# Staging of the block-closing generators in the seven-product feed-forward section

A Trainium2 kernel in Tile, reviewed for correctness before it was run.

## The reference

~~~python
import jax, jax.numpy as jnp
from jax import lax
import numpy as np
D_MODEL = 2048
BATCH = 1
SEQ = 512
DEPTH = 1
GRID_W = 64
CTX_LEN = 256
FOURIER_GROUPS = 4
FOURIER_GROUP_W = 128
FOURIER_W = FOURIER_GROUPS * FOURIER_GROUP_W
MLA_HEADS = 8
Q_RANK = 512
KV_RANK = 256
QK_NOPE = 128
QK_ROPE = 64
QK_HEAD = QK_NOPE + QK_ROPE
V_HEAD = 128
ROPE_THETA = 10000.0
AXIS_PAIRS = QK_ROPE // 4
Q_BLOCK = 128
CONV_W = 512
CONV_K = 3
N_BRANCH = 3
D_FF = ((8 * D_MODEL // 3 + 255) // 256) * 256
N_MOD = 6
RMS_EPS = 1e-6
OFF_F = 0
OFF_CQ = OFF_F + FOURIER_W
OFF_CKV = OFF_CQ + Q_RANK
OFF_KR = OFF_CKV + KV_RANK
OFF_CX = OFF_KR + QK_ROPE
OFF_CB = OFF_CX + CONV_W
OFF_CC = OFF_CB + CONV_W
OFF_G = OFF_CC + CONV_W
N_IN = OFF_G + N_BRANCH * D_MODEL
kernel_name = "hybrid_fourier_mla_shortconv_dit"
def rms_norm(x, gain):
    xf = x.astype(jnp.float32)
    y = xf * lax.rsqrt(jnp.mean(jnp.square(xf), axis=-1, keepdims=True) + RMS_EPS)
    return (y * gain.astype(jnp.float32)).astype(x.dtype)
def modulate(h, shift, scale):
    return h * (1.0 + scale) + shift
def axial_rope_tables(rows, dtype):
    row = jnp.repeat(jnp.arange(rows), GRID_W)
    col = jnp.tile(jnp.arange(GRID_W), rows)
    inv_freq = ROPE_THETA ** (-jnp.arange(AXIS_PAIRS, dtype=jnp.float32) / AXIS_PAIRS)
    ang = jnp.concatenate([row[:, None] * inv_freq, col[:, None] * inv_freq], axis=-1)
    return jnp.cos(ang)[:, None, :].astype(dtype), jnp.sin(ang)[:, None, :].astype(dtype)
def apply_rope(x, cos, sin):
    x1, x2 = x[..., : QK_ROPE // 2], x[..., QK_ROPE // 2:]
    return jnp.concatenate([x1 * cos - x2 * sin, x1 * sin + x2 * cos], axis=-1)
def rope_tail(x, rope):
    if rope is None:
        return x
    cos, sin = rope
    return jnp.concatenate([x[..., :QK_NOPE], apply_rope(x[..., QK_NOPE:], cos, sin)], axis=-1)
def mla_queries(p_cq, lw, rope):
    B, T, _ = p_cq.shape
    cq = rms_norm(p_cq, lw["q_a_norm"])
    q = (cq @ lw["w_uq"]).reshape(B, T, MLA_HEADS, QK_HEAD)
    q = rms_norm(q, lw["q_norm"])
    return rope_tail(q, rope)
def mla_keys_values(p_ckv, p_kr, lw, rope):
    B, T, _ = p_ckv.shape
    ckv = rms_norm(p_ckv, lw["kv_a_norm"])
    kv = (ckv @ lw["w_ukv"]).reshape(B, T, MLA_HEADS, QK_NOPE + V_HEAD)
    k_nope, v = kv[..., :QK_NOPE], kv[..., QK_NOPE:]
    k_rope = jnp.broadcast_to(p_kr[:, :, None, :], (B, T, MLA_HEADS, QK_ROPE))
    k = rms_norm(jnp.concatenate([k_nope, k_rope], axis=-1), lw["k_norm"])
    return rope_tail(k, rope), v
def attention(q, k, v):
    B, T, H, Dh = q.shape
    nb = T // Q_BLOCK
    scale = QK_HEAD ** -0.5
    qb = q.reshape(B, nb, Q_BLOCK, H, Dh).transpose(1, 0, 2, 3, 4)
    def one_block(q_blk):
        s = jnp.einsum("bqhd,bkhd->bhqk", q_blk, k).astype(jnp.float32) * scale
        pr = jax.nn.softmax(s, axis=-1).astype(v.dtype)
        return jnp.einsum("bhqk,bkhd->bqhd", pr, v)
    out = lax.map(one_block, qb)
    return out.transpose(1, 0, 2, 3, 4).reshape(B, T, H * V_HEAD)
def fourier_mix(pf):
    B, T, _ = pf.shape
    f = pf.astype(jnp.float32).reshape(B, T, FOURIER_GROUPS, FOURIER_GROUP_W)
    f = jnp.fft.fft2(f, axes=(1, 3), norm="ortho").real
    return f.reshape(B, T, FOURIER_W).astype(pf.dtype)
def short_conv_mix(px, pb, pc, conv_w):
    u = pc * px
    up = jnp.pad(u, ((0, 0), (1, 1), (0, 0)))
    y = up[:, :-2] * conv_w[0] + up[:, 1:-1] * conv_w[1] + up[:, 2:] * conv_w[2]
    return pb * y
def merge_branches(p, attn, lw):
    B, T, _ = p.shape
    y_f = fourier_mix(p[..., OFF_F:OFF_CQ]) @ lw["w_f_out"]
    y_m = attn @ lw["w_mla_out"]
    y_c = short_conv_mix(p[..., OFF_CX:OFF_CB], p[..., OFF_CB:OFF_CC], p[..., OFF_CC:OFF_G],
                         lw["conv_w"]) @ lw["w_conv_out"]
    g = jax.nn.sigmoid(p[..., OFF_G:] + lw["b_gate"]).reshape(B, T, N_BRANCH, D_MODEL)
    merged = g[..., 0, :] * y_f + g[..., 1, :] * y_m + g[..., 2, :] * y_c
    return merged @ lw["w_out"]
def latent_mixer(p, rope, k_ctx, v_ctx, lw):
    q = mla_queries(p[..., OFF_CQ:OFF_CKV], lw, rope)
    k, v = mla_keys_values(p[..., OFF_CKV:OFF_KR], p[..., OFF_KR:OFF_CX], lw, rope)
    attn = attention(q, jnp.concatenate([k_ctx, k], axis=1), jnp.concatenate([v_ctx, v], axis=1))
    return merge_branches(p, attn, lw)
def context_mixer(pc, k_ctx, v_ctx, lw):
    q = mla_queries(pc[..., OFF_CQ:OFF_CKV], lw, None)
    return merge_branches(pc, attention(q, k_ctx, v_ctx), lw)
def swiglu(h, lw):
    return (jax.nn.silu(h @ lw["w_ffn_gate"]) * (h @ lw["w_ffn_up"])) @ lw["w_ffn_down"]
def setup_inputs(seed: int = 0) -> dict:
    key = jax.random.key(seed)
    ks = jax.random.split(key, 24)
    L, D = DEPTH, D_MODEL
    def nrm(k, shape):
        return jax.random.normal(k, shape, jnp.float32)
    def w(k, shape, fan_in, gain=1.0):
        return (gain * fan_in ** -0.5) * nrm(k, shape)
    def g(k, shape):
        return 1.0 + 0.01 * nrm(k, shape)
    def b(k, shape):
        return 0.02 * nrm(k, shape)
    return {
        "x": nrm(ks[0], (BATCH, SEQ, D)),
        "c": nrm(ks[1], (BATCH, D)),
        "ctx": nrm(ks[2], (BATCH, CTX_LEN, D)),
        "c_ctx": nrm(ks[3], (D,)),
        "w_ada": w(ks[4], (L, D, N_MOD * D), D, 0.5),
        "b_ada": b(ks[5], (L, N_MOD * D)),
        "norm_mix": g(ks[6], (L, D)),
        "norm_ffn": g(ks[7], (L, D)),
        "w_in": w(ks[8], (L, D, N_IN), D),
        "b_gate": b(ks[9], (L, N_BRANCH * D)),
        "q_a_norm": g(ks[10], (L, Q_RANK)),
        "kv_a_norm": g(ks[11], (L, KV_RANK)),
        "w_uq": w(ks[12], (L, Q_RANK, MLA_HEADS * QK_HEAD), Q_RANK),
        "w_ukv": w(ks[13], (L, KV_RANK, MLA_HEADS * (QK_NOPE + V_HEAD)), KV_RANK),
        "q_norm": g(ks[14], (L, QK_HEAD)),
        "k_norm": g(ks[15], (L, QK_HEAD)),
        "w_f_out": w(ks[16], (L, FOURIER_W, D), FOURIER_W),
        "w_mla_out": w(ks[17], (L, MLA_HEADS * V_HEAD, D), MLA_HEADS * V_HEAD),
        "conv_w": w(ks[18], (L, CONV_K, CONV_W), CONV_K),
        "w_conv_out": w(ks[19], (L, CONV_W, D), CONV_W),
        "w_out": w(ks[20], (L, D, D), D),
        "w_ffn_gate": w(ks[21], (L, D, D_FF), D),
        "w_ffn_up": w(ks[22], (L, D, D_FF), D),
        "w_ffn_down": w(ks[23], (L, D_FF, D), D_FF),
    }
def reference(x, c, ctx, c_ctx, w_ada, b_ada, norm_mix, norm_ffn, w_in, b_gate,
              q_a_norm, kv_a_norm, w_uq, w_ukv, q_norm, k_norm,
              w_f_out, w_mla_out, conv_w, w_conv_out, w_out,
              w_ffn_gate, w_ffn_up, w_ffn_down):
    B, S, D = x.shape
    rows = S // GRID_W
    rope = axial_rope_tables(rows, x.dtype)
    ada_lat = jax.nn.silu(c)
    ada_ctx = jax.nn.silu(c_ctx)
    xc = ctx
    for l in range(DEPTH):
        last = l == DEPTH - 1
        lw = {
            "w_in": w_in[l], "b_gate": b_gate[l],
            "q_a_norm": q_a_norm[l], "kv_a_norm": kv_a_norm[l],
            "w_uq": w_uq[l], "w_ukv": w_ukv[l], "q_norm": q_norm[l], "k_norm": k_norm[l],
            "w_f_out": w_f_out[l], "w_mla_out": w_mla_out[l],
            "conv_w": conv_w[l], "w_conv_out": w_conv_out[l], "w_out": w_out[l],
            "w_ffn_gate": w_ffn_gate[l], "w_ffn_up": w_ffn_up[l], "w_ffn_down": w_ffn_down[l],
        }
        mod = (ada_lat @ w_ada[l] + b_ada[l]).reshape(B, N_MOD, 1, D)
        modc = (ada_ctx @ w_ada[l] + b_ada[l]).reshape(N_MOD, D)
        h = modulate(rms_norm(x, norm_mix[l]), mod[:, 0], mod[:, 1])
        hc = modulate(rms_norm(xc, norm_mix[l]), modc[0], modc[1])
        p = h @ lw["w_in"]
        if last:
            pc = hc @ lw["w_in"][:, OFF_CKV:OFF_CX]
            pc_ckv, pc_kr = pc[..., :KV_RANK], pc[..., KV_RANK:]
        else:
            pc = hc @ lw["w_in"]
            pc_ckv, pc_kr = pc[..., OFF_CKV:OFF_KR], pc[..., OFF_KR:OFF_CX]
        k_ctx, v_ctx = mla_keys_values(pc_ckv, pc_kr, lw, None)
        x = x + mod[:, 2] * latent_mixer(p, rope, k_ctx, v_ctx, lw)
        if not last:
            xc = xc + modc[2] * context_mixer(pc, k_ctx, v_ctx, lw)
        h2 = modulate(rms_norm(x, norm_ffn[l]), mod[:, 3], mod[:, 4])
        x = x + mod[:, 5] * swiglu(h2, lw)
        if not last:
            hc2 = modulate(rms_norm(xc, norm_ffn[l]), modc[3], modc[4])
            xc = xc + modc[5] * swiglu(hc2, lw)
    return x
_first_inputs = setup_inputs
def setup_inputs(seed=0):
    import zlib
    import numpy as np
    out = dict(_first_inputs(seed))
    spreads = {}
    factors = {}
    for name, (base, spread) in spreads.items():
        noise = np.random.default_rng([zlib.crc32(name.encode()), seed]).standard_normal(out[name].shape)
        drawn = base * np.exp(spread * noise) if base else spread * noise
        out[name] = __import__('jax').numpy.asarray(drawn.astype(out[name].dtype))
    for name, factor in factors.items():
        out[name] = (out[name] * factor).astype(out[name].dtype)
    return out
_narrow_inputs = setup_inputs
def setup_inputs(seed=0):
    out = dict(_narrow_inputs(seed))
    wider = {'ctx': 11.48,
     'c_ctx': 4.07,
     'norm_mix': 12.0,
     'norm_ffn': 12.0,
     'b_gate': 12.0,
     'q_a_norm': 12.0,
     'kv_a_norm': 12.0,
     'w_uq': 4.99,
     'q_norm': 12.0,
     'k_norm': 12.0}
    for name, times in wider.items():
        mean = out[name].mean()
        out[name] = (mean + times * (out[name] - mean)).astype(out[name].dtype)
    return out
_drawn_inputs = setup_inputs
def setup_inputs(seed=0):
    import zlib
    import numpy as np
    out = dict(_drawn_inputs(seed))
    spreads = {}
    factors = {'ctx': 8.0, 'q_a_norm': 8.0, 'kv_a_norm': 8.0, 'w_uq': 2.958, 'q_norm': 8.0, 'k_norm': 8.0}
    for name, (base, spread) in spreads.items():
        noise = np.random.default_rng([zlib.crc32(name.encode()), seed]).standard_normal(out[name].shape)
        drawn = base * np.exp(spread * noise) if base else spread * noise
        out[name] = __import__('jax').numpy.asarray(drawn.astype(out[name].dtype))
    for name, factor in factors.items():
        out[name] = (out[name] * factor).astype(out[name].dtype)
    return out
~~~

## The kernel before

This version deadlocked:

~~~text
DeadlockException: Deadlock detected!
Tile pfd_26904 (needed by I-26905, InstMatmult from kernel.py::845) is waiting for a slot of tag 'sp' of pool 'ps4' (bufs=2); all of that tag's slots are held by pfd_26539, pfd_26609.
Tile whi_26953 (needed by I-26955, InstTensorCopy from kernel.py::64) is waiting for a slot of tag 'fhi' of pool 'wforms' (bufs=3); all of that tag's slots are held by whi_26766, whi_26820, whi_26885.
Tile raw_26947 (needed by I-26948, InstDMACopy from kernel.py::739) is waiting for a slot of tag 'raw' (without tag= or offset=, a tile's tag is its name) of pool 'wforms' (bufs=2); all of that tag's slots are held by raw_26814, raw_26879.
If the tiles on a line above must be live at the same time, raise bufs= for their tag or give some of them another tag.
  line 954, in kernel: with _tile.TileContext(nc, schedule_with_timeline_sim=True) as tc:
~~~

Parts that the change does not touch are left out, as marked.

~~~python
import math
from contextlib import ExitStack
import concourse.bass as bass
import concourse.tile as tile
from concourse import mybir
from concourse.masks import make_identity
from concourse._compat import with_exitstack
F32 = mybir.dt.float32
F32R = mybir.dt.float32r
BF16 = mybir.dt.bfloat16
AF = mybir.ActivationFunctionType
ALU = mybir.AluOpType
AX = mybir.AxisListType
PS = bass.MemoryType.PSUM
DR = bass.MemoryType.DRAM
P = 128
T = 512
D = 2048
KT = D // P
NCTX = 256
DFF = 5632
H = 8
NOPE = 128
ROPE = 64
KEYS = T + NCTX
OFF_CQ, OFF_CKV, OFF_CX, OFF_CB, OFF_CC, OFF_G = 512, 1024, 1344, 1856, 2368, 2880
EPS = 1e-6
@with_exitstack
def hybrid_block(ctx: ExitStack, tc: tile.TileContext, I, out):
# ... lines 30 to 33 left out
    const = ctx.enter_context(tc.tile_pool(name="const", bufs=1))
    tmp = ctx.enter_context(tc.tile_pool(name="tmp", bufs=3))
    small = ctx.enter_context(tc.tile_pool(name="small", bufs=2))
    ypool = ctx.enter_context(tc.tile_pool(name="ypool", bufs=8))
    dram = ctx.enter_context(tc.tile_pool(name="dram", bufs=1, space=DR))
    padr = ctx.enter_context(tc.tile_pool(name="padr", bufs=1, side="right"))
    for pool, n in ((const, 56), (padr, 56)):
        pad = pool.tile([P, n], F32, name="pad")
        nc.gpsimd.memset(pad, 0.0)
    def t2(name="t2"):
        return tmp.tile([P, 512], F32, tag="t2", name=name)
    def yt(name, dt):
        return ypool.tile([P, 2, 512], dt, tag="yt", name=name)
    def tk(t):
        return slice(t * P, (t + 1) * P)
    def split_load(src, a, n):
        raw = stage.tile([P, a, n], F32, tag="raw", name="raw")
        nc.sync.dma_start(raw, src)
        hi = stage.tile([P, a, n], F32R, tag="whi", name="whi")
        lo = stage.tile([P, a, n], F32R, tag="wlo", name="wlo")
# ... lines 54 to 65 left out
    ident = const.tile([P, P], F32, name="ident")
    make_identity(nc, ident)
    ones = const.tile([P, P], F32, name="ones")
    nc.vector.memset(ones, 1.0)
    mhalf = const.tile([P, 8], F32, name="mhalf")
    nc.vector.memset(mhalf, -0.5)
    cols = const.tile([P, P], F32, name="cols")
    cols2 = const.tile([P, P], F32, name="cols2")
    C_C, C_CC, C_NM, C_NF, C_BG, C_QA, C_KVA, C_QN, C_KN = 0, 16, 32, 48, 64, 112, 116, 118, 119
# ... lines 75 to 77 left out
    silc = const.tile([P, 32], F32, name="silc")
    modc = const.tile([P, 4, 16], F32, name="modc")
    a2 = const.tile([P, 16], F32, name="a2")
    AL = const.tile([P, KT, 2], F32, name="AL")
    SH = const.tile([P, KT, 2], F32, name="SH")
    gqk = const.tile([P, 1], F32, name="gqk")
    st_q = const.tile([P, 4], F32, name="st_q")
    rcq = const.tile([P, 4], F32, name="rcq")
    rcq2 = const.tile([P, 4], F32, name="rcq2")
    st_kv = const.tile([P, 6], F32, name="st_kv")
    rkv = const.tile([P, 6], F32, name="rkv")
    rkv2 = const.tile([P, 6], F32, name="rkv2")
    krss = const.tile([P, 6], F32, name="krss")
    krot = const.tile([P, 6, ROPE], F32, name="krot")
    spx = [dram.tile([P, 2, 512], F32, name=f"spx{i}") for i in range(8)]
    spa = [dram.tile([P, 512], F32, name=f"spa{i}") for i in range(KT)]
    spg = [dram.tile([P, 512], F32, name=f"spg{i}") for i in range(KT)]
    spn = [[dram.tile([P, 2, 512], F32, name=f"spn{c}_{i}") for i in range(8)] for c in range(3)]
    spf = [dram.tile([P, 4, 256], F32, name=f"spf{i}") for i in range(DFF // 256)]
    actx = ExitStack()
    actp = actx.enter_context(tc.tile_pool(name="act1", bufs=16, reuse_waits="tile"))
    stage = actx.enter_context(tc.tile_pool(name="stage1", bufs=3, reuse_waits="tile"))
    sx = ExitStack()
    spool = sx.enter_context(tc.tile_pool(name="spool", bufs=6, reuse_waits="tile"))
    rx = ExitStack()
    rawpool = rx.enter_context(tc.tile_pool(name="rawpool", bufs=5, side="right", reuse_waits="tile"))
    psx = ExitStack()
    psp = psx.enter_context(tc.tile_pool(name="ps0", bufs=5, space=PS, reuse_waits="tile"))
    def bank(tag, name, bufs):
        return psp.tile([P, 512], F32, tag=tag, name=name, bufs=bufs)
    def act(name, dt):
        return actp.tile([P, 2, 512], dt, tag="act", name=name)
    order = ExitStack()
    order.enter_context(tc.manual_schedule(engines={mybir.EngineType.SP}))
    xs = small.tile([P, 4, 2], F32, name="xs", bufs=1)
# ... lines 113 to 121 left out
    def tok_stats(r, half, ss):
        for t, x in enumerate(r):
            junk = tmp.tile([P, 1024], BF16, tag="junk", name="junk", bufs=1)
            nc.scalar.activation(junk, x, AF.Square, accum_out=ss[:, t, half:half + 1])
    xr_ = [load_tok(I["x"][0], 4, 0, xs, lambda: spool.tile([P, 1024], F32, tag="s", name="xtok")),
           load_tok(I["x"][0], 4, 1, xs, lambda: actp.tile([P, 1024], F32, tag="act", name="xtok"))]
# ... lines 128 to 162 left out
    cst = [actp.tile([P, 8, P], F32R, tag="act", name=f"cst{i}") for i in range(2)]
# ... lines 164 to 170 left out
    def bcast_rows(dst, rs, n):
        pt = bank("tp", "ptb", 2)
        for t in range(n):
            dg = small.tile([P, P], F32, tag="dg", name="dg", bufs=2)
# ... lines 175 to 177 left out
    def row_rstd(ss, n, width):
        ms = small.tile([P, 8], F32, tag="ms", name="ms")
        nc.vector.tensor_tensor(ms[:, :n], ss[:, :, 0], ss[:, :, 1], op=add)
        nc.vector.tensor_scalar(ms[:, :n], ms[:, :n], 1.0 / width, EPS, op0=mul, op1=add)
        rs = small.tile([P, 8], F32, tag="rs", name="rs")
        rsq(rs[:, :n], ms[:, :n])
        return rs
    rbc = spool.tile([P, 512], F32, tag="rbc", name="rbc", bufs=1)
# ... lines 186 to 190 left out
    rbc_c = spool.tile([P, NCTX], F32, tag="rbcc", name="rbc_c", bufs=1)
    POOL_UNITS = (0, 2, 4)
# ... lines 193 to 200 left out
    for c in range(8):
        gv = bank("gv", "gv", 1) if c % 2 else bank("ps", "gv", 5)
        late = []
        for k2 in range(8):
            if k2 % 2:
                raw = stage.tile([P, 2, 2, 256], F32, tag="raw", name="raws")
            else:
                raw = rawpool.tile([P, 2, 2, 256], F32, tag="raws", name="raws", bufs=4)
# ... lines 209 to 212 left out
            hi = stage.tile([P, 2, 512], F32R, tag="whi", name="whi")
            lo = stage.tile([P, 2, 512], F32R, tag="wlo", name="wlo")
# ... lines 215 to 233 left out
        gs = small.tile([P, 4, 2, 2], F32, tag="gs", name="gs")
        nc.vector.tensor_copy(gs.rearrange("p a b c -> p (a b c)"), pt[:, :16])
        g2 = small.tile([P, 4, 2], F32, tag="g2", name="g2")
# ... lines 237 to 252 left out
        rawf = stage.tile([P, 2, 512], F32, tag="raw", name="rawf")
        nc.sync.dma_start(rawf, w_in[2 * c * P:2 * (c + 1) * P, 0:512].rearrange("(k p) n -> p k n", p=P))
        for j in range(2):
            fhi = rawpool.tile([P, 512], F32R, tag="fhi", name="fhi", bufs=3)
            flo = rawpool.tile([P, 512], F32R, tag="flo", name="flo", bufs=3)
# ... lines 258 to 260 left out
    Fh = [spool.tile([P, 2, 512], F32R, tag="s", name=f"Fh{i}") for i in range(2)]
    Fl = [spool.tile([P, 2, 512], F32R, tag="s", name=f"Fl{i}") for i in range(2)]
# ... lines 263 to 268 left out
    def mod_step(b, kt):
        raw = stage.tile([P, 1024], F32, tag="raw", name="raw")
        nc.sync.dma_start(raw, w_ada[kt * P:(kt + 1) * P, 2 * D + b * 1024:2 * D + (b + 1) * 1024])
        if kt == 0:
            mod_acc[0] = apool.tile([P, 1024], F32, tag="macc", name="macc", bufs=1)
# ... lines 274 to 276 left out
        if kt == KT - 1:
            acc = mod_acc[0]
            pt = bank("tp", "ptm", 2)
            hi = stage.tile([P, 2, 512], F32R, tag="whi", name="mhi")
            lo = stage.tile([P, 2, 512], F32R, tag="wlo", name="mlo")
# ... lines 282 to 303 left out
    cqp = cqx.enter_context(tc.tile_pool(name="cqp", bufs=4, side="right", reuse_waits="tile"))
    cqr = [spool.tile([P, 2, 512], F32, tag="s", name=f"cqr{i}") for i in range(2)]
    ctok = [[None, None], [None, None]]
    cqps = [bank("ps", f"cqp{t}", 5) for t in range(4)]
    for k2 in range(8):
        w = wblk(w_in, 2 * k2, 2, OFF_CQ, 512)
        nc.sync.dma_start(spx[k2], xT[k2])
        if 2 <= k2 < 6:
            i, t = (k2 - 2) // 2, k2 % 2
            ctok[i][t] = ypool.tile([P, 1024], F32, tag="yt", name="ctok")
# ... lines 314 to 318 left out
    for t in range(4):
        junk = tmp.tile([P, 1024], BF16, tag="junk", name="junk", bufs=1)
# ... lines 321 to 325 left out
    cqT = [[cqp.tile([P, 512], F32R, tag="cq3", name=f"cqT{j}{s}", bufs=8) for s in range(2)] for j in range(4)]
# ... lines 327 to 334 left out
    cs = small.tile([P, 2, 2], F32, name="cs", bufs=1)
# ... lines 336 to 338 left out
    for q in range(4):
        hch[q] = ypool.tile([P, 4, NCTX], F32R, tag="yt", name=f"hch{q}")
        hcl[q] = ypool.tile([P, 4, NCTX], F32R, tag="yt", name=f"hcl{q}")
# ... lines 342 to 364 left out
    kvr = [spool.tile([P, 3, 320], F32, tag="s", name=f"kvr{i}") for i in range(2)]
    for t in range(6):
        junk = tmp.tile([P, 1024], BF16, tag="junk", name="junk", bufs=1)
# ... lines 368 to 372 left out
    psp = psx.enter_context(tc.tile_pool(name="ps1", bufs=6, space=PS, reuse_waits="tile"))
    gx = ExitStack()
    gpool = gx.enter_context(tc.tile_pool(name="gpool", bufs=8, side="right", reuse_waits="tile"))
# ... lines 376 to 379 left out
    def rope_tables(pool, gain, name):
        cs = t2("rcs")[:, :256].rearrange("p (t s f) -> p t s f", t=4, s=2)
        nc.sync.dma_start(cs, I["rope"].rearrange("(t p) (s f) -> p t s f", p=P, s=2))
        gb = const.tile([P, ROPE], F32, name="gb" + name)
        nc.sync.dma_start(gb, gain[0, NOPE:].partition_broadcast(P))
        C = pool.tile([P, 4, ROPE], F32, tag="C" + name, name="C" + name, bufs=1)
        S = pool.tile([P, 4, ROPE], F32, tag="S" + name, name="S" + name, bufs=1)
# ... lines 387 to 394 left out
    for t in range(6):
        kr = kvr[t // 3][:, t % 3, 256:320]
        if t < 4:
            a = small.tile([P, 2, ROPE], F32, tag="ra", name="ra")
            b = small.tile([P, 2, ROPE], F32, tag="rb", name="rb")
# ... lines 400 to 405 left out
    ckvT = [[cqp.tile([P, KEYS], F32R, tag="cq2", name=f"ckvT{j}{s}", bufs=4) for s in range(2)] for j in range(2)]
# ... lines 407 to 416 left out
    TH = T // 2 + 2
    G = [ypool.tile([P, 2, 2, 272], F32R, tag="yt", name=f"G{g}")[:, :, :, :TH] for g in range(4)]
# ... lines 419 to 445 left out
    kv0p = cqx.enter_context(tc.tile_pool(name="kv0p", bufs=2, side="right", reuse_waits="tile"))
    ax = ExitStack()
    apool = ax.enter_context(tc.tile_pool(name="apool", bufs=2, side="right", reuse_waits="tile"))
    sel = apool.tile([P, 2, P], F32R, tag="sel", bufs=1, name="sel")
# ... lines 450 to 464 left out
    for i in range(2):
# ... lines 466 to 468 left out
        for n in range(2):
            ct = 2 * i + n
            wv = [cols2[:, C2_CW + 4 * k + ct:C2_CW + 4 * k + ct + 1] for k in range(3)]
            uu = apool.tile([P, 512], F32, tag="cu", name="cu", bufs=2)
            yy = apool.tile([P, 512], F32, tag="cy", name="cy", bufs=2)
# ... lines 474 to 487 left out
    def gate(b, j, n, pp):
        s = apool.tile([P, 512], F32, tag="sg", name="sg", bufs=4)
# ... lines 490 to 510 left out
    raw = stage.tile([P, 2, 512], F32, tag="raw", name="raw")
    nc.sync.dma_start(raw, w_ukv[:, :512].rearrange("(k p) n -> p k n", p=P))
    kv0 = [kv0p.tile([P, 2, 512], F32R, tag="kv0", name=f"kv0{s}", bufs=2) for s in range(2)]
# ... lines 514 to 518 left out
    bpool = bx.enter_context(tc.tile_pool(name="bpool", bufs=4, reuse_waits="tile"))
    stage = bx.enter_context(tc.tile_pool(name="stageb", bufs=2, reuse_waits="tile"))
    rpool = bx.enter_context(tc.tile_pool(name="rpool", bufs=2, side="right", reuse_waits="tile"))
    psx = ExitStack()
    psp = psx.enter_context(tc.tile_pool(name="ps2", bufs=2, space=PS, reuse_waits="tile"))
    Cq, Sq, _ = rope_tables(rpool, I["q_norm"], "q")
    heads, attn = {}, []
    def prep(hp):
        kT = [bpool.tile([P, 4, KEYS], F32R, tag="kT", name=f"kT{s}") for s in range(2)]
        vv = [[bpool.tile([P, 3, 2, P], F32R, tag="vh", name=f"vh{u}"),
               kv0p.tile([P, 3, 2, P], F32R, tag="kv0", name=f"vl{u}", bufs=2) if hp == H // 2 - 1
               else ypool.tile([P, 3, 2, P], F32R, tag="yt", name=f"vl{u}")] for u in range(2)]
        qT = [bpool.tile([P, 4 - 2 * s, 512], F32R, tag=f"qT{s}", name=f"qT{s}", bufs=2) for s in range(2)]
        sq = small.tile([P, 4, 2], F32, tag="sq", name="sq")
        qsc = small.tile([P, 4, 2], F32, tag="qsc", name="qsc")
        heads[hp] = (qT, kT, vv, qsc)
        W = {}
        def kv_mm(t):
# ... lines 537 to 539 left out
            if hp == 0 and t % 2:
                ps = psp.tile([P, 2, 512], F32, tag="sc", name="kvps", bufs=2)[:, 0]
# ... lines 542 to 546 left out
            ss = small.tile([P, 2], F32, tag="kss", name="kss")
            junk = tmp.tile([P, 1024], BF16, tag="junk", name="junk", bufs=1)
# ... lines 549 to 551 left out
            rk = small.tile([P, 2], F32, tag="rk", name="rk")
# ... lines 553 to 556 left out
            kn = small.tile([P, 2], F32, tag="kn", name="kn")
# ... lines 558 to 573 left out
        def q_mm(t):
            if t == 0:
                W["q"] = [wblk(w_uq, 2 * i, 2, hp * 384, 384) for i in range(2)]
            if hp == 0 and t % 2:
                ps = psp.tile([P, 2, 512], F32, tag="sc", name="qps", bufs=2)[:, 0]
# ... lines 579 to 584 left out
            junk = tmp.tile([P, 1024], BF16, tag="junk", name="junk", bufs=1)
# ... lines 586 to 589 left out
            ra = small.tile([P, 2, ROPE], F32, tag="ra", name="ra")
            rb = small.tile([P, 2, ROPE], F32, tag="rb", name="rb")
# ... lines 592 to 614 left out
        for mmf, trf, n in ((kv_mm, kv_tr, 6), (q_mm, q_tr, 4)):
            for t in range(n):
# ... lines 617 to 619 left out
                prev = (trf, t, r)
                yield
        prev[0](*prev[1:])
        yield
    def scores(i):
        hp, h, qt = i // 8, i // 4 % 2, i % 4
        qT, kT, vv, qsc = heads[hp]
        sc = psp.tile([P, 2, 512], F32, tag="sc", name="sc", bufs=2)
# ... lines 628 to 634 left out
        mx = small.tile([P, 1], F32, tag="mx", name="mx")
        nc.vector.reduce_max(mx, s3, axis=AX.XY)
        nb = small.tile([P, 1], F32, tag="nb", name="nb")
        nc.vector.tensor_scalar(nb, mx, qsc[:, qt, h:h + 1], -1.0, op0=mul, op1=mul)
        pr = rpool.tile([P, 2, 384], F32, tag="pr", name="pr")
        sm = small.tile([P, 1], F32, tag="sm", name="sm")
        nc.scalar.activation(pr, s3, AF.Exp, bias=nb, scale=qsc[:, qt, h:h + 1], accum_out=sm)
        ri = small.tile([P, 1], F32, tag="ri", name="ri")
# ... lines 643 to 664 left out
    for _ in prep(0):
        pass
    NI = 4 * H
    nxt = iter(())
    PTs = {}
    prs = {0: scores(0)}
    for i in range(NI):
        if i % 8 == 0 and i // 8 + 1 < H // 2:
            nxt = prep(i // 8 + 1)
        if i % 2 == 0:
            PTs[i // 2] = [[rpool.tile([P, 3, 256], F32R, tag=f"PT{s}", name=f"PT{s}", bufs=3) for s in range(2)]
                           for _ in range(2)]
        if i + 1 < NI:
            prs[i + 1] = scores(i + 1)
        if i % 2 == 0 and i > 0:
            weigh(i - 1, PTs.pop(i // 2 - 1))
        transp(i, prs.pop(i), PTs[i // 2])
        next(nxt, None)
        if i % 8 in (1,3,5,6):
            next(nxt, None)
    weigh(NI - 1, PTs.pop(NI // 2 - 1))
    psx.close()
    bx.close()
    cqx.close()
    act2x = ExitStack()
    actp = act2x.enter_context(tc.tile_pool(name="act2", bufs=16, reuse_waits="tile"))
    stage = act2x.enter_context(tc.tile_pool(name="stage2", bufs=3, reuse_waits="tile"))
    ex = ExitStack()
    ep = ex.enter_context(tc.tile_pool(name="ep1", bufs=2, side="right", reuse_waits="tile"))
    psx = ExitStack()
    psp = psx.enter_context(tc.tile_pool(name="ps3", bufs=6, space=PS, reuse_waits="tile"))
    def ak(kt):
        return attn[kt // 2][0][:, kt % 2], attn[kt // 2][1][:, kt % 2]
    mh, ml = [], []
    for j in range(8):
        mh.append(act(f"mh{j}", F32R))
        ml.append(act(f"ml{j}", F32R))
        ld = []
        for n in range(2):
            g = ep.tile([P, 512], F32, tag="lg", name="lg", bufs=4)
            a = ep.tile([P, 512], F32, tag="la", name="la", bufs=4)
            nc.sync.dma_start(g, spg[2 * j + n])
            nc.sync.dma_start(a, spa[2 * j + n])
            ld.append((g, a))
        ym = proj_pair(I["w_mla_out"][0], 256 * j, 8, ak, "pym")
        for n in range(2):
            g, a = ld[n]
            nc.vector.tensor_tensor(g, g, ym[n], op=mul)
            nc.gpsimd.tensor_tensor(a, a, g, op=add)
            split_to(mh[j][:, n], ml[j][:, n], a)
    def mk(kt):
        return mh[kt // 2][:, kt % 2], ml[kt // 2][:, kt % 2]
    ex.close()
    MS = (0, 3, 2, 5, 4, 6, 1)
    FO = (0, 2, 6, 4, 3, 1, 5)
    wg, wu, wd = I["w_ffn_gate"][0], I["w_ffn_up"][0], I["w_ffn_down"][0]
    NP = DFF // 256
    CH = ((0, 8), (8, 8), (16, 6))
    wx = ExitStack()
    wpool = wx.enter_context(tc.tile_pool(name="wforms", bufs=3, side="right", reuse_waits="tile"))
    raws, forms = {}, {}
    seq = [[("u" if w else "g", j, "h", (wg, wu)[w], 0, 8) for w in (0, 1)] for j in range(NP)]
    seq = [seq[0]] + [[b] for p in seq[1:-1] for b in p] + [seq[-1]]
    for q, (p0, n_p) in enumerate(CH):
        d = [(q, j, q, wd, 2 * p0, n_p) for j in range(8)]
        seq += [d[0:2]] + [[b] for b in d[2:6]] + ([d[6:8]] if q < 2 else [[b] for b in d[6:8]])
    G = []
    for bs in seq:
        G += [(b, c) for c in range(bs[0][5] // 2) for b in bs]
    def load_w(i):
        if i < len(G):
            (_, j, _, w, r0, _), c = G[i]
            r0 = (r0 + 4 * c) * P
            raws[i] = wpool.tile([P, 2, 4, P], F32, tag="raw", name="raw", bufs=2)
            nc.sync.dma_start(raws[i].rearrange("p u (b q) n -> p (u b) (q n)", b=2),
                              w[r0:r0 + 4 * P, 256 * j:256 * j + 256].rearrange("(k p) n -> p k n", p=P))
    def form_w(i):
        if i < len(G):
            r = raws.pop(i)
            f = wpool.tile([P, 2, 4, P], F32, tag="wsum", name="wsum", bufs=2)
            nc.gpsimd.tensor_tensor(f[:, :, 0:2], r[:, :, 1:3], r[:, :, 3:4].broadcast_to([P, 2, 2, P]), op=add)
            nc.gpsimd.tensor_tensor(f[:, :, 2], f[:, :, 0], r[:, :, 2], op=add)
            nc.gpsimd.tensor_tensor(f[:, :, 3], f[:, :, 2], r[:, :, 0], op=add)
            hi = wpool.tile([P, 2, 7, P], F32R, tag="fhi", name="whi")
            lo = wpool.tile([P, 2, 7, P], F32R, tag="flo", name="wlo")
            split_to(hi[:, :, 0:3], lo[:, :, 0:3], r[:, :, 0:3])
            split_to(hi[:, :, 3:7], lo[:, :, 3:7], f)
            forms[i] = (hi, lo)
    ex = ExitStack()
    ep = ex.enter_context(tc.tile_pool(name="ep2", bufs=2, side="right", reuse_waits="tile"))
    xa = [None] * 8
    sqa = ep.tile([P, 512], F32, tag="sqa", name="sqa", bufs=1)
    nc.vector.scalar_tensor_tensor(a2, modc[:, 2], 1.0, cols[:, C_NF:C_NF + 16], op0=add, op1=mul)
    pms = bank("tp", "pms", 2)
    def mk(kt):
        return mh[kt // 2][:, kt % 2], ml[kt // 2][:, kt % 2]
    def sumsq(s, start, stop):
        for t in range(4):
            nc.tensor.matmul(pms[:, t:t + 1], s[:, tk(t)], ones[:, :1], start=start and t == 0, stop=stop and t == 3)
    order = ExitStack()
    for j in range(8):
        xr = ep.tile([P, 2, 512], F32, tag="xr", name="xr", bufs=1)
        nc.sync.dma_start(xr, spx[j])
        if j == 7:
            sumsq(sqa, True, False)
        po = proj_pair(I["w_out"][0], 256 * j, KT, mk, "pwo")
        xn = ep.tile([P, 2, 512], F32, tag="xn", name="xn", bufs=1)
        xa[j] = yt(f"xa{j}", F32)
        if j == 7:
            order.enter_context(tc.manual_schedule())
            load_w(3)
            load_w(4)
        for n in range(2):
            kt = 2 * j + n
            nc.vector.scalar_tensor_tensor(xn[:, n], po[n], modc[:, 0, kt:kt + 1], xr[:, n], op0=mul, op1=add)
            if kt == 0:
                nc.scalar.activation(sqa, xn[:, n], AF.Square)
            else:
                s = t2("sq2")
                nc.scalar.activation(s, xn[:, n], AF.Square)
                if j < 7:
                    nc.gpsimd.tensor_tensor(sqa, sqa, s, op=add)
                else:
                    sumsq(s, False, n == 1)
        for n in range(2):
            nc.scalar.activation(xa[j][:, n], xn[:, n], AF.Copy, scale=a2[:, 2 * j + n:2 * j + n + 1])
        nc.sync.dma_start(spn[0][j], xn)
        if j in (3, 4, 5):
            load_w(j - 3)
            form_w(j - 3)
    ms = small.tile([P, 8], F32, tag="ms", name="ms")
    nc.vector.tensor_scalar(ms[:, :4], pms[:, :4], 1.0 / D, EPS, op0=mul, op1=add)
    rs = small.tile([P, 8], F32, tag="rs", name="rs")
    rsq(rs[:, :4], ms[:, :4])
    rb2 = bank("tp", "ptb", 2)
    for t in range(4):
        dg = ep.tile([P, P], F32, tag="dg2", name="dg2", bufs=4)
        nc.vector.tensor_scalar(dg, ident, rs[:, t:t + 1], None, op0=mul)
        nc.tensor.matmul(rb2[:, tk(t)], ones, dg, start=True, stop=True)
    rbs = tmp.tile([P, 512], F32, tag="junk", name="rbs", bufs=1)
    nc.scalar.copy(rbs, rb2)
    def norm(c, rb):
        h = xa[c]
        nc.vector.tensor_tensor(h, h, rb.unsqueeze(1).broadcast_to([P, 2, 512]), op=mul)
        for j in range(2):
            nc.scalar.activation(h[:, j], h[:, j], AF.Identity, bias=modc[:, 1, 2 * c + j:2 * c + j + 1])
    norm(0, rb2)
    ex.close()
    psx.close()
    act2x.close()
    mx_ = ExitStack()
    mpool = mx_.enter_context(tc.tile_pool(name="mpool", bufs=8, reuse_waits="tile"))
    psx = ExitStack()
    psp = psx.enter_context(tc.tile_pool(name="ps4", bufs=2, space=PS, reuse_waits="tile"))
    mv, arr = {}, {}
    def load_a(q, p):
        arr[q, p] = yt("araw", F32)
        nc.sync.dma_start(arr[q, p].rearrange("p a (b n) -> p (a b) n", b=2), spf[CH[q][0] + p])
    def form_t(q, p):
        b = (xa[p] if q == "h" else arr.pop((q, p))).rearrange("p k (h t) -> p (k h) t", h=2)
        ta = t2("ta").rearrange("p (a n) -> p a n", a=2)
        tb = t2("tb").rearrange("p (a n) -> p a n", a=2)
        m = mpool.tile([P, 2, 7, 256], F32R, tag="mv", name=f"mv{p}")
        nc.gpsimd.tensor_tensor(ta, b[:, 3:4].broadcast_to([P, 2, 256]), b[:, 1:3], op=sub)
        split_to(m[:, 0, 0:3], m[:, 1, 0:3], b[:, 0:3])
        if q == "h" and p < 7:
            norm(p + 1, rbs)
        nc.vector.tensor_tensor(tb[:, 1], b[:, 1], ta[:, 1], op=sub)
        nc.vector.tensor_tensor(tb[:, 0], b[:, 0], tb[:, 1], op=sub)
        nc.scalar.copy(m[:, 0, 4:6], ta)
        nc.scalar.copy(m[:, 0, 3:7:3], tb)
        nc.vector.tensor_tensor(m[:, 1, 4:6], ta, m[:, 0, 4:6].bitcast(F32), op=sub)
        nc.vector.tensor_tensor(m[:, 1, 3:7:3], tb, m[:, 0, 3:7:3].bitcast(F32), op=sub)
        mv[q, p] = m
    def products(sp, hi, lo, q, c, n_p):
        for u in range(2):
            m = mv[q, 2 * c + u]
            first, last = c + u == 0, 2 * c + u == n_p - 1
            for f in FO:
                o = sp[:, f]
                nc.tensor.matmul(o, hi[:, u, f], m[:, 0, MS[f]], start=first and f % 2 == 0, stop=False, skip_group_check=True)
                nc.tensor.matmul(o, lo[:, u, f], m[:, 0, MS[f]], start=False, stop=False, skip_group_check=True)
                nc.tensor.matmul(o, hi[:, u, f], m[:, 1, MS[f]], start=False, stop=last, skip_group_check=True)
    def recombine(sp, out):
        wk = yt("wk", F32).rearrange("p a (b n) -> p (a b) n", b=2)
        nc.scalar.copy(wk[:, 0], sp[:, 2])
        nc.vector.tensor_tensor(wk[:, 1], sp[:, 5], wk[:, 0], op=sub)
        nc.vector.tensor_tensor(wk[:, 2:4], sp[:, 3:5], wk[:, 1:2].broadcast_to([P, 2, 256]), op=add)
        nc.vector.tensor_tensor(out[:, 0], sp[:, 0], wk[:, 0], op=add)
        nc.vector.tensor_tensor(out[:, 1], sp[:, 6], wk[:, 2], op=sub)
        nc.vector.tensor_tensor(out[:, 2], sp[:, 1], wk[:, 3], op=add)
        nc.vector.tensor_tensor(out[:, 3], sp[:, 4], wk[:, 2], op=add)
    halves = {}
    def close_block(kind, j, sp):
        if kind not in ("g", "u"):
            xd = yt("xd", F32)
            nc.sync.dma_start(xd, spn[kind][j])
        o = yt("fo", F32)
        ob = o.rearrange("p a (b n) -> p (a b) n", b=2)
        recombine(sp, ob)
        yield
        if kind == "g":
            nc.scalar.activation(ob, ob, AF.Silu)
            halves[j] = ob
        elif kind == "u":
            g = halves.pop(j)
            nc.gpsimd.tensor_tensor(g, g, ob, op=mul)
            nc.sync.dma_start(spf[j], g)
        else:
            for n in range(2):
                kt = 2 * j + n
                nc.vector.scalar_tensor_tensor(xd[:, n], o[:, n], modc[:, 3, kt:kt + 1], xd[:, n], op0=mul, op1=add)
            if kind < 2:
                nc.sync.dma_start(spn[kind + 1][j], xd)
            else:
                yield
                pt = sp[:, 0:4]
                for t in range(4):
                    for n in range(2):
                        nc.tensor.transpose(pt[:, t, n * P:(n + 1) * P], xd[:, n, tk(t)], ident)
                ot = yt("ot", F32).rearrange("p a (b n) -> p (a b) n", b=2)
                nc.vector.tensor_copy(ot[:, 0:2], pt[:, 0:2])
                nc.scalar.copy(ot[:, 2:4], pt[:, 2:4])
                nc.sync.dma_start(out[:, 256 * j:256 * j + 256].rearrange("(t p) d -> p t d", p=P), ot)
    beside = {}
    def at(i, *w):
        beside.setdefault(i, []).append(w)
    for p in range(2, 8):
        at(p - 2, form_t, "h", p)
    for q in range(3):
        i0 = next(i for i, (b, c) in enumerate(G) if b[0] == q) - 8
        for p, (x, y) in enumerate(zip((2, 3, 4, 6, 7, 9, 10, 12), range(CH[q][1]))):
            at(i0 + x - 2, load_a, q, p)
            at(i0 + x, form_t, q, p)
    norm(1, rbs)
    form_t("h", 0)
    form_t("h", 1)
    sps, closing = {}, []
    for i, (b, c) in enumerate(G):
        if i:
            load_w(i + 4)
            form_w(i + 2)
        for x in list(closing):
            if next(x, 0) == 0:
                closing.remove(x)
        for w in beside.pop(i, ()):
            w[0](*w[1:])
        if c == 0:
            sps[b[:2]] = psp.tile([P, 8, 256], F32, tag="sp", name="pf" + {"g": "g", "u": "u"}.get(b[0], "d"))
        products(sps[b[:2]], *forms.pop(i), b[2], c, b[5])
        if c == b[5] // 2 - 1:
            closing.append(close_block(b[0], b[1], sps.pop(b[:2])))
    for x in closing:
        for _ in x:
            pass
    order.close()
    psx.close()
    mx_.close()
    wx.close()
_INS = ["x", "c", "ctx", "c_ctx", "w_ada", "b_ada", "norm_mix", "norm_ffn", "w_in", "b_gate", "q_a_norm", "kv_a_norm",
        "w_uq", "w_ukv", "q_norm", "k_norm", "w_f_out", "w_mla_out", "conv_w", "w_conv_out", "w_out",
        "w_ffn_gate", "w_ffn_up", "w_ffn_down"]
def _tables():
    import numpy as np
    t = np.arange(T)
    inv = (np.float32(10000.0) ** (-np.arange(16, dtype=np.float32) / np.float32(16))).astype(np.float32)
    ang = np.concatenate([(t // 64)[:, None].astype(np.float32) * inv, (t % 64)[:, None].astype(np.float32) * inv], axis=1)
    rope = np.concatenate([np.cos(ang), np.sin(ang)], axis=1).astype(np.float32)
    a = 2 * np.pi * ((t[:, None] * np.arange(T // 2 + 2)[None]) % T) / T
    dft_t = np.stack([np.cos(a), np.sin(a)]).astype(np.float32)
    n = np.arange(P)
    b = 2 * np.pi * ((n[:, None] * n[None]) % P) / P
    dft_c = (np.stack([np.cos(b), np.sin(b)]) / math.sqrt(T * P)).astype(np.float32)
    return {"rope": rope, "dft_t": dft_t, "dft_c": dft_c}
def kernel(**inputs):
    import numpy as _np
    import concourse.bacc as _bacc
    import concourse.tile as _tile
    from concourse import mybir as _mybir
    from concourse.bass_utils import run_bass_kernel_spmd as _run
    nc = _bacc.Bacc("TRN2", target_bir_lowering=False, num_devices=1, dynamic_dma_scratch_size=2048)
    arrays, aps = {}, {}
    given = {n: inputs[n] for n in _INS}
    given.update(_tables())
    for name, v in given.items():
        a = _np.ascontiguousarray(v)
        arrays[f"in_{name}_dram"] = a
        aps[name] = nc.dram_tensor(f"in_{name}_dram", a.shape, _mybir.dt.from_np(a.dtype), kind="ExternalInput").ap()
    o = nc.dram_tensor("out_0_dram", (T, D), _mybir.dt.from_np(_np.dtype("float32")), kind="ExternalOutput").ap()
    with _tile.TileContext(nc, schedule_with_timeline_sim=True) as tc:
        hybrid_block(tc, aps, o)
    r = _run(nc, [arrays], core_ids=[0])
    return r.results[0]["out_0_dram"].reshape(1, T, D)
~~~

## The change

The feed-forward matmuls use a seven-product 2x2 scheme with two four-bank PSUM tiles, and each finished block is closed by a generator that advances one stage per trip of the main loop. The previous build stopped because a down-projection block of the last chunk kept its PSUM tile one trip too long. The change keeps the pause after recombination only for gate and up blocks. Down blocks now recombine and add the residual in one stage, so the last chunk's transposes come one trip earlier and free the tile before the next block needs it.

~~~diff
--- before.py
+++ after.py
@@ -861,9 +861,10 @@
             nc.sync.dma_start(xd, spn[kind][j])
         o = yt("fo", F32)
         ob = o.rearrange("p a (b n) -> p (a b) n", b=2)
         recombine(sp, ob)
-        yield
+        if kind in ("g", "u"):
+            yield
         if kind == "g":
             nc.scalar.activation(ob, ob, AF.Silu)
             halves[j] = ob
         elif kind == "u":
~~~

## The check

The check is the build for the chip, then a run in the instruction-level simulator with its race detector on. The run must end, and the outputs must be finite and agree with the reference within bounds. The ways it can end:

A. it passes
B. a data race: two accesses to the same memory (SBUF, PSUM or DRAM) that nothing orders, a PSUM bank conflict among them
C. a semaphore race: a wait that different increments can meet, or an increment or clear that is not ordered with a wait and can change what the wait sees
D. deadlock or hang: instructions wait on each other for ever, whether the build finds the cycle, the simulator stops, or the run times out
E. NaN or inf turns up in an output or on the way
F. wrong values: finite, but they differ from the reference by more than the check allows
G. a read of memory that was never written or still holds another tile's data, or an access out of bounds
H. the build refuses the kernel: no space, an operand or instruction that the hardware rules do not allow, or a check of the builder such as low-precision accumulation
I. the chip stops the program with an error

## The review, before the run

**PSUM slots of `sp` (bufs=2, four banks each).** The section runs under `tc.manual_schedule()`, so each engine keeps program order.

Let the last chunk start at trip s, with `n_p` = 6 and so three steps per block. The pair d0, d1 ends at s+4 and s+5, and d2 takes a slot at s+6.
- Before: d0 recombined at s+5, added at s+6 and transposed at s+7. On PE those transposes came after d2's matmuls, which needed d0's slot. That is the reported cycle.
- After: d0 recombines and adds at s+5. Its transposes and `ot` copies run at s+6, ahead of d2's `products`.
- d1 is freed at s+7 and d3 starts at s+9. d2 is freed at s+10 and d4 starts at s+12. The later singles repeat this, and the final drain finishes d7.

Chunks 0 and 1 release at recombination. The pair d6, d7 recombines at e and e+1, while the next pair starts at e+1 and e+2. Gate and up blocks are unchanged.

**Weight slots.** `load_w(i + 4)` waits for `form_w(i + 2)`, which needs no later SP transfer. `form_w(i + 2)` needs the slot of form i-1, already consumed by PE. No cycle.

**`yt` slots.** The worst overlap at s+6 is `xd` and `ot` of d0 plus `xd`, `fo` and `wk` of d1. That is five of eight, and every release lies earlier in program order.

**`mv` slots.** The down-chunk forms at i0+2, 3, 4, 6, 7, 9, 10, 12 each follow the last use of the slot they take.

**PSUM bits.** Per the Trainium skill (PSUM — Partial Sum Buffer), a first matmul clears bits over its whole bank. `FO` starts 0, 2, 6, 4 before 3, 1, 5, so each odd half finds clear bits and overwrites. The final copies read separate banks: `pt[:, 0:2]` on VectorE and `pt[:, 2:4]` on ScalarE.

**Algebra.** Expanding `MS`, `form_w`, `form_t` and `recombine` gives r0b0+r2b2, r0b1+r2b3, r1b0+r3b2 and r1b1+r3b3. These are correct, as are the rows of `wd`, the `spf` layout and the output transposes.

**DRAM.** The `spn[0]` to `spn[1]` to `spn[2]` chain and the `spf` reads all follow their writes, and these are tracked tiles.

**Normalisation of `xa`: the least trusted place.** `norm(c, rb)` works in place: it multiplies `xa[c]` by the reciprocal RMS, then adds the shift `modc[:, 1]`.
- Chunk 0 is normalised once by `norm(0, rb2)`.
- `form_t("h", p)` calls `norm(p + 1, rbs)` for p < 7, which covers chunks 1 to 7 once each.
- The code also calls `norm(1, rbs)` explicitly, immediately before `form_t("h", 0)`.

Chunk 1 is therefore normalised twice, with no guard. Features 256 to 511 of h2 become (x·a·r + s)·r + s. `form_t("h", 1)` reads that result, and every gate and up block uses it.

The size matters. The `kv_a_norm` gains near 8 put v and the attention output near 8, so the mixer output is about 4. With modulation near 0.3, x has RMS about 1.65 and r is about 0.6.

One eighth of h2 is then off by roughly 40 percent plus an extra shift. Gate and up values move by about 0.15, and the final output by about 0.05 RMS against 1.65, near 3 percent. The three-pass hi/lo float32r products suggest far tighter bounds. Tile orders the two passes properly, so there is no race and no NaN, only finite wrong numbers. The earlier build stopped before any values were compared, so this could not have shown.

**Other risks.** Pools and operand rules were evidently accepted up to scheduling. Checks after scheduling remain a small unknown.

A 0.09, B 0.02, C 0.01, D 0.06, E 0.01, F 0.78, G 0.01, H 0.01, I 0.01

Forecast: F

## The result

The version gave wrong values.

~~~text
output 0 (1, 512, 2048): relative error 3.084e-02 (under 2e-2 is asked for); farthest at (0, 447, 268): -0.42986583709716797 for 0.14333820343017578
~~~

## The repair

A later version passed the same check. Against the failing version:

~~~diff
--- before.py
+++ after.py
@@ -87,19 +87,20 @@
     st_kv = const.tile([P, 6], F32, name="st_kv")
     rkv = const.tile([P, 6], F32, name="rkv")
     rkv2 = const.tile([P, 6], F32, name="rkv2")
     krss = const.tile([P, 6], F32, name="krss")
     krot = const.tile([P, 6, ROPE], F32, name="krot")
     spx = [dram.tile([P, 2, 512], F32, name=f"spx{i}") for i in range(8)]
     spa = [dram.tile([P, 512], F32, name=f"spa{i}") for i in range(KT)]
     spg = [dram.tile([P, 512], F32, name=f"spg{i}") for i in range(KT)]
     spn = [[dram.tile([P, 2, 512], F32, name=f"spn{c}_{i}") for i in range(8)] for c in range(3)]
-    spf = [dram.tile([P, 4, 256], F32, name=f"spf{i}") for i in range(DFF // 256)]
+    spf = [dram.tile([P, 3, 256], F32, name=f"spf{i}") for i in range(DFF // 256)]
+    spt = [dram.tile([P, 2, 4, 256], F32, name=f"spt{i}") for i in range(DFF // 256)]
     actx = ExitStack()
     actp = actx.enter_context(tc.tile_pool(name="act1", bufs=16, reuse_waits="tile"))
     stage = actx.enter_context(tc.tile_pool(name="stage1", bufs=3, reuse_waits="tile"))
     sx = ExitStack()
     spool = sx.enter_context(tc.tile_pool(name="spool", bufs=6, reuse_waits="tile"))
     rx = ExitStack()
     rawpool = rx.enter_context(tc.tile_pool(name="rawpool", bufs=5, side="right", reuse_waits="tile"))
     psx = ExitStack()
     psp = psx.enter_context(tc.tile_pool(name="ps0", bufs=5, space=PS, reuse_waits="tile"))
@@ -713,19 +714,19 @@
             nc.gpsimd.tensor_tensor(a, a, g, op=add)
             split_to(mh[j][:, n], ml[j][:, n], a)
     def mk(kt):
         return mh[kt // 2][:, kt % 2], ml[kt // 2][:, kt % 2]
     ex.close()
     MS = (0, 3, 2, 5, 4, 6, 1)
     FO = (0, 2, 6, 4, 3, 1, 5)
     wg, wu, wd = I["w_ffn_gate"][0], I["w_ffn_up"][0], I["w_ffn_down"][0]
     NP = DFF // 256
-    CH = ((0, 8), (8, 8), (16, 6))
+    CH = ((0, 6), (6, 8), (14, 8))
     wx = ExitStack()
     wpool = wx.enter_context(tc.tile_pool(name="wforms", bufs=3, side="right", reuse_waits="tile"))
     raws, forms = {}, {}
     seq = [[("u" if w else "g", j, "h", (wg, wu)[w], 0, 8) for w in (0, 1)] for j in range(NP)]
     seq = [seq[0]] + [[b] for p in seq[1:-1] for b in p] + [seq[-1]]
     for q, (p0, n_p) in enumerate(CH):
         d = [(q, j, q, wd, 2 * p0, n_p) for j in range(8)]
         seq += [d[0:2]] + [[b] for b in d[2:6]] + ([d[6:8]] if q < 2 else [[b] for b in d[6:8]])
     G = []
@@ -796,52 +797,72 @@
     nc.vector.tensor_scalar(ms[:, :4], pms[:, :4], 1.0 / D, EPS, op0=mul, op1=add)
     rs = small.tile([P, 8], F32, tag="rs", name="rs")
     rsq(rs[:, :4], ms[:, :4])
     rb2 = bank("tp", "ptb", 2)
     for t in range(4):
         dg = ep.tile([P, P], F32, tag="dg2", name="dg2", bufs=4)
         nc.vector.tensor_scalar(dg, ident, rs[:, t:t + 1], None, op0=mul)
         nc.tensor.matmul(rb2[:, tk(t)], ones, dg, start=True, stop=True)
     rbs = tmp.tile([P, 512], F32, tag="junk", name="rbs", bufs=1)
-    nc.scalar.copy(rbs, rb2)
     def norm(c, rb):
         h = xa[c]
-        nc.vector.tensor_tensor(h, h, rb.unsqueeze(1).broadcast_to([P, 2, 512]), op=mul)
+        if c == 0:
+            for j in range(2):
+                nc.vector.tensor_tensor(h[:, j], h[:, j], rb, op=mul)
+        else:
+            nc.vector.tensor_tensor(h, h, rb.unsqueeze(1).broadcast_to([P, 2, 512]), op=mul)
         for j in range(2):
             nc.scalar.activation(h[:, j], h[:, j], AF.Identity, bias=modc[:, 1, 2 * c + j:2 * c + j + 1])
     norm(0, rb2)
+    nc.scalar.copy(rbs, rb2)
     ex.close()
     psx.close()
     act2x.close()
     mx_ = ExitStack()
     mpool = mx_.enter_context(tc.tile_pool(name="mpool", bufs=8, reuse_waits="tile"))
     psx = ExitStack()
     psp = psx.enter_context(tc.tile_pool(name="ps4", bufs=2, space=PS, reuse_waits="tile"))
     mv, arr = {}, {}
-    def load_a(q, p):
-        arr[q, p] = yt("araw", F32)
-        nc.sync.dma_start(arr[q, p].rearrange("p a (b n) -> p (a b) n", b=2), spf[CH[q][0] + p])
-    def form_t(q, p):
-        b = (xa[p] if q == "h" else arr.pop((q, p))).rearrange("p k (h t) -> p (k h) t", h=2)
+    def load_t(q, p):
+        m = mv[q, p] = mpool.tile([P, 2, 7, 256], F32R, tag="mv", name=f"mv{p}")
+        arr[q, p] = yt("araw", F32).rearrange("p a (b n) -> p (a b) n", b=2)
+        nc.sync.dma_start(arr[q, p][:, 0:3], spf[CH[q][0] + p])
+        nc.sync.dma_start(m[:, :, 3:7].bitcast(F32), spt[CH[q][0] + p])
+    def split_t(q, p):
+        m = mv[q, p]
+        split_to(m[:, 0, 0:3], m[:, 1, 0:3], arr.pop((q, p))[:, 0:3])
+    def sums(b):
         ta = t2("ta").rearrange("p (a n) -> p a n", a=2)
         tb = t2("tb").rearrange("p (a n) -> p a n", a=2)
-        m = mpool.tile([P, 2, 7, 256], F32R, tag="mv", name=f"mv{p}")
         nc.gpsimd.tensor_tensor(ta, b[:, 3:4].broadcast_to([P, 2, 256]), b[:, 1:3], op=sub)
-        split_to(m[:, 0, 0:3], m[:, 1, 0:3], b[:, 0:3])
-        if q == "h" and p < 7:
-            norm(p + 1, rbs)
+        return ta, tb
+    def sums2(b, ta, tb):
         nc.vector.tensor_tensor(tb[:, 1], b[:, 1], ta[:, 1], op=sub)
         nc.vector.tensor_tensor(tb[:, 0], b[:, 0], tb[:, 1], op=sub)
-        nc.scalar.copy(m[:, 0, 4:6], ta)
-        nc.scalar.copy(m[:, 0, 3:7:3], tb)
-        nc.vector.tensor_tensor(m[:, 1, 4:6], ta, m[:, 0, 4:6].bitcast(F32), op=sub)
-        nc.vector.tensor_tensor(m[:, 1, 3:7:3], tb, m[:, 0, 3:7:3].bitcast(F32), op=sub)
-        mv[q, p] = m
+    def split_sums(h, l, ta, tb):
+        nc.scalar.copy(h[:, 1:3], ta)
+        nc.scalar.copy(h[:, 0:4:3], tb)
+        nc.vector.tensor_tensor(l[:, 1:3], ta, h[:, 1:3].bitcast(F32), op=sub)
+        nc.vector.tensor_tensor(l[:, 0:4:3], tb, h[:, 0:4:3].bitcast(F32), op=sub)
+    def form_h(p):
+        b = xa[p].rearrange("p k (h t) -> p (k h) t", h=2)
+        m = mv["h", p] = mpool.tile([P, 2, 7, 256], F32R, tag="mv", name=f"mv{p}")
+        if p == 0:
+            split_to(m[:, 0, 0:2], m[:, 1, 0:2], b[:, 0:2])
+            split_to(m[:, 0, 2], m[:, 1, 2], b[:, 2])
+            t = sums(b)
+        else:
+            t = sums(b)
+            split_to(m[:, 0, 0:3], m[:, 1, 0:3], b[:, 0:3])
+        if p < 6:
+            norm(p + 2, rbs)
+        sums2(b, *t)
+        split_sums(m[:, 0, 3:7], m[:, 1, 3:7], *t)
     def products(sp, hi, lo, q, c, n_p):
         for u in range(2):
             m = mv[q, 2 * c + u]
             first, last = c + u == 0, 2 * c + u == n_p - 1
             for f in FO:
                 o = sp[:, f]
                 nc.tensor.matmul(o, hi[:, u, f], m[:, 0, MS[f]], start=first and f % 2 == 0, stop=False, skip_group_check=True)
                 nc.tensor.matmul(o, lo[:, u, f], m[:, 0, MS[f]], start=False, stop=False, skip_group_check=True)
                 nc.tensor.matmul(o, hi[:, u, f], m[:, 1, MS[f]], start=False, stop=last, skip_group_check=True)
@@ -849,78 +870,99 @@
         wk = yt("wk", F32).rearrange("p a (b n) -> p (a b) n", b=2)
         nc.scalar.copy(wk[:, 0], sp[:, 2])
         nc.vector.tensor_tensor(wk[:, 1], sp[:, 5], wk[:, 0], op=sub)
         nc.vector.tensor_tensor(wk[:, 2:4], sp[:, 3:5], wk[:, 1:2].broadcast_to([P, 2, 256]), op=add)
         nc.vector.tensor_tensor(out[:, 0], sp[:, 0], wk[:, 0], op=add)
         nc.vector.tensor_tensor(out[:, 1], sp[:, 6], wk[:, 2], op=sub)
         nc.vector.tensor_tensor(out[:, 2], sp[:, 1], wk[:, 3], op=add)
         nc.vector.tensor_tensor(out[:, 3], sp[:, 4], wk[:, 2], op=add)
     halves = {}
-    def close_block(kind, j, sp):
-        if kind not in ("g", "u"):
-            xd = yt("xd", F32)
-            nc.sync.dma_start(xd, spn[kind][j])
+    def load_x(kind, j):
+        xds[j] = yt("xd", F32)
+        nc.sync.dma_start(xds[j], spn[kind][j])
+    def close_block(kind, j, sp, wait):
         o = yt("fo", F32)
         ob = o.rearrange("p a (b n) -> p (a b) n", b=2)
         recombine(sp, ob)
-        if kind in ("g", "u"):
+        if kind == "g":
             yield
-        if kind == "g":
             nc.scalar.activation(ob, ob, AF.Silu)
             halves[j] = ob
         elif kind == "u":
+            yield
             g = halves.pop(j)
             nc.gpsimd.tensor_tensor(g, g, ob, op=mul)
-            nc.sync.dma_start(spf[j], g)
+            nc.sync.dma_start(spf[j], g[:, 0:3])
+            yield
+            t = sums(g)
+            sums2(g, *t)
+            yield
+            h, l = [yt(n, F32R).rearrange("p a (b n) -> p (a b) n", b=2) for n in ("th", "tl")]
+            split_sums(h, l, *t)
+            nc.sync.dma_start(spt[j][:, 0], h.bitcast(F32))
+            nc.sync.dma_start(spt[j][:, 1], l.bitcast(F32))
         else:
+            xd = xds.pop(j)
+            if wait:
+                for n in range(2):
+                    kt = 2 * j + n
+                    nc.vector.scalar_tensor_tensor(xd[:, n], o[:, n], modc[:, 3, kt:kt + 1], xd[:, n], op0=mul, op1=add)
+                if kind < 2:
+                    nc.sync.dma_start(spn[kind + 1][j], xd)
+                    return
+                for _ in range(wait):
+                    yield
+            pt = (sp if wait else psp.tile([P, 8, 256], F32, tag="sp", name="pto"))[:, 0:4]
+            ot = yt("ot", F32).rearrange("p a (b n) -> p (a b) n", b=2)
             for n in range(2):
-                kt = 2 * j + n
-                nc.vector.scalar_tensor_tensor(xd[:, n], o[:, n], modc[:, 3, kt:kt + 1], xd[:, n], op0=mul, op1=add)
-            if kind < 2:
-                nc.sync.dma_start(spn[kind + 1][j], xd)
+                if not wait:
+                    kt = 2 * j + n
+                    nc.vector.scalar_tensor_tensor(xd[:, n], o[:, n], modc[:, 3, kt:kt + 1], xd[:, n], op0=mul, op1=add)
+                for t in range(4):
+                    nc.tensor.transpose(pt[:, t, n * P:(n + 1) * P], xd[:, n, tk(t)], ident)
+            nc.scalar.copy(ot[:, 0:2], pt[:, 0:2])
+            if wait:
+                nc.scalar.copy(ot[:, 2:4], pt[:, 2:4])
             else:
-                yield
-                pt = sp[:, 0:4]
-                for t in range(4):
-                    for n in range(2):
-                        nc.tensor.transpose(pt[:, t, n * P:(n + 1) * P], xd[:, n, tk(t)], ident)
-                ot = yt("ot", F32).rearrange("p a (b n) -> p (a b) n", b=2)
-                nc.vector.tensor_copy(ot[:, 0:2], pt[:, 0:2])
-                nc.scalar.copy(ot[:, 2:4], pt[:, 2:4])
-                nc.sync.dma_start(out[:, 256 * j:256 * j + 256].rearrange("(t p) d -> p t d", p=P), ot)
-    beside = {}
+                nc.vector.tensor_copy(ot[:, 2:4], pt[:, 2:4])
+            nc.sync.dma_start(out[:, 256 * j:256 * j + 256].rearrange("(t p) d -> p t d", p=P), ot)
+    beside, xds = {}, {}
     def at(i, *w):
         beside.setdefault(i, []).append(w)
     for p in range(2, 8):
-        at(p - 2, form_t, "h", p)
+        at(p - 2, form_h, p)
     for q in range(3):
-        i0 = next(i for i, (b, c) in enumerate(G) if b[0] == q) - 8
-        for p, (x, y) in enumerate(zip((2, 3, 4, 6, 7, 9, 10, 12), range(CH[q][1]))):
-            at(i0 + x - 2, load_a, q, p)
-            at(i0 + x, form_t, q, p)
+        i0 = next(i for i, (b, c) in enumerate(G) if b[0] == q)
+        n0 = (-6, -5, -4, -2, -1, 1, 2, 4) if q != 1 else (-8, -7, -4, -3, -2, 0, 1, 3)
+        for p in range(CH[q][1]):
+            at(i0 + n0[p], load_t, q, p)
+            at(i0 + n0[p] + 1, split_t, q, p)
     norm(1, rbs)
-    form_t("h", 0)
-    form_t("h", 1)
+    form_h(0)
+    form_h(1)
     sps, closing = {}, []
     for i, (b, c) in enumerate(G):
+        for x in list(closing):
+            if next(x, 0) == 0:
+                closing.remove(x)
         if i:
             load_w(i + 4)
             form_w(i + 2)
-        for x in list(closing):
-            if next(x, 0) == 0:
-                closing.remove(x)
         for w in beside.pop(i, ()):
             w[0](*w[1:])
         if c == 0:
             sps[b[:2]] = psp.tile([P, 8, 256], F32, tag="sp", name="pf" + {"g": "g", "u": "u"}.get(b[0], "d"))
+        last = c == b[5] // 2 - 1
+        if last and b[0] not in ("g", "u"):
+            load_x(b[0], b[1])
         products(sps[b[:2]], *forms.pop(i), b[2], c, b[5])
-        if c == b[5] // 2 - 1:
-            closing.append(close_block(b[0], b[1], sps.pop(b[:2])))
+        if last:
+            closing.append(close_block(b[0], b[1], sps.pop(b[:2]), 0 if i == len(G) - 1 else 1 if b[1] == 0 else 2))
     for x in closing:
         for _ in x:
             pass
     order.close()
     psx.close()
     mx_.close()
     wx.close()
 _INS = ["x", "c", "ctx", "c_ctx", "w_ada", "b_ada", "norm_mix", "norm_ffn", "w_in", "b_gate", "q_a_norm", "kv_a_norm",
         "w_uq", "w_ukv", "q_norm", "k_norm", "w_f_out", "w_mla_out", "conv_w", "w_conv_out", "w_out",
~~~

## Which parts matter

Each of these was run through the same check:

- only the part of the repair at lines 96 to 96 (from `spf = [dram.tile([P, 4, 256], F32, name=f"spf{i}") for i in range(DFF `) of the failing version: was refused by the build ("AssertionError: in_.size() = 131072, out.size() = 98304 in_.shape = (128, 4, 256), out.shape = (128, 3, 256) /   line 957, in kernel: hybrid_block(tc, aps, o) /   line 910, in hybrid_block: if next(x, 0) == 0:")
- only the part of the repair at lines 722 to 808 (from `CH = ((0, 8), (8, 8), (16, 6))`) of the failing version: was refused by the build ("  line 958, in kernel: with _tile.TileContext(nc, schedule_with_timeline_sim=True) as tc:")
- the repair without its part at lines 722 to 808 (from `CH = ((0, 8), (8, 8), (16, 6))`) of the failing version: passed the check

## Why

**The fault.** `norm(c, rb)` works in place. It multiplies `xa[c]` by the reciprocal RMS of each token, then adds the shift `modc[:, 1, ...]` through `AF.Identity`. It is right only if it runs once per chunk.

In the failing version the calls come in this order:
- `norm(0, rb2)` normalises chunk 0.
- The line `norm(1, rbs)` ahead of the main loop normalises chunk 1.
- `form_t("h", 0)` follows, and its lines `if q == "h" and p < 7:` and `norm(p + 1, rbs)` normalise chunk 1 again.
- `form_t("h", 1)` then reads chunk 1 and normalises chunk 2. The calls for p = 2 to 6 cover chunks 3 to 7, once each.

**The arithmetic.** With xa = x·a, reciprocal RMS r and shift s, chunk 1 should hold x·a·r + s. It holds (x·a·r + s)·r + s. The error is (x·a·r + s)(r − 1) + s, on features 256 to 511 of the 2048 in h2.

Every gate and up block contracts over all eight chunks (`"h"`, `n_p` 8). The error therefore enters every hidden value and, through the down projection, every output column. The residual is safe, because it comes from `spn`, not `xa`. Both passes are tracked accesses to one tile, so they are ordered; the values stayed finite, and only the final comparison objected. It reported 3.084e-02 against 2e-2. The two values at the farthest point differ by about 0.573.

**The change under review is not the cause.** The `if kind in ("g", "u"):` before `yield` moves when a down block adds its residual, not what it computes. The two normalisations stand in the earlier version too, but that build deadlocked before any value was compared. With the deadlock gone, the values were compared for the first time between these two versions.

**What the repair does.** `form_h` has `if p < 6:` and `norm(p + 2, rbs)`. The explicit `norm(1, rbs)` stays. Chunks 0 and 1 are normalised by the explicit calls and chunks 2 to 7 by `form_h` for p = 0 to 5, so each is done once and before its own `form_h`. The repair as a whole is a cure, since its outputs agree with the reference within the bound.

**What the part runs settle.**
- The repair without lines 722 to 808 passed. The new `CH` split and the per-half multiply for `c == 0` are therefore not needed.
- That part alone was refused when the TileContext was left, and the exception itself is not shown. By line count (the `with` line moves from 955 to 958), that run had lost `nc.scalar.copy(rbs, rb2)` without its later re-insertion. `rbs` was then read but never written. Whether this or the new `CH` caused the refusal is not settled.
- The `spf` part alone was refused because a four-row source of 131072 elements met a three-row destination of 98304. That part already declares the `spt` tiles; it only makes sense together with the rewritten `close_block`, which stores `g[:, 0:3]`, and with the new `load_t`.

**What stays open.** No run isolates `norm(p + 2, rbs)` from the rewritten `close_block`, the `spt` tiles and the new load order. Read as code, `sums`, `sums2` and `split_sums` compute the same quantities as the old `form_t`. Only the `norm` lines change how often a chunk is normalised. The smallest repair is to delete the explicit `norm(1, rbs)`, or to make the call `norm(p + 2, rbs)` under `p < 6` (either one not run).

## On a chip

Yes: the instructions themselves normalise and shift chunk 1 twice, so a chip executing them in order would compute the same kind of wrong output, and nothing in the double pass itself would raise an error. This rests on the code alone; no chip run is shown.

## The review in hindsight

The review named the fault and the letter. The deciding step was to list which call normalises which chunk: "which covers chunks 1 to 7 once each", set beside "The code also calls `norm(1, rbs)` explicitly". It followed untouched code outside the changed `close_block`, and noted that "The earlier build stopped before any values were compared".

Its size estimate, "near 3 percent", agrees with the reported 3.084e-02.

One step was weaker than it reads. "The three-pass hi/lo float32r products suggest far tighter bounds" took the tolerance from the kernel's style. The bound was 2e-2, so the error exceeds it by a factor of about 1.5 only. With a smaller feed-forward contribution beside the residual, or a looser bound, the same double normalisation could have passed, and the estimate was rough enough that this margin deserved saying. The diagnosis itself does not depend on it.

## What to carry to other kernels

When an in-place step is called both in a prologue and one item ahead from inside a loop or helper, write out the list of indices each call covers and check that every index appears exactly once. A double application can be fully ordered and finite, as it was here, and then of the checks only the comparison with the reference can show it. When a change cures a build failure, review the values of the whole kernel, because the earlier version never reached the comparison.
